# A change to a kernel

A Trainium2 kernel in Tile for eight cores. Each change is traced through the code before it is run; then its result is given, and at the end why.

## The inputs

From the reference program:

~~~python
D_MODEL = 1024
BATCH = 1
SEQ = 512
DEPTH = 1
D_MIX = D_MODEL
C_CONV = D_MIX // 4
C_POOL = D_MIX // 4
C_ATTN = D_MIX - C_CONV - C_POOL
DIFF_HEADS = 4
DIFF_HEAD_DIM = C_ATTN // (2 * DIFF_HEADS)
CONV_WIDTH = 31
POOL_WINDOWS = (2, 4, 8, 16)
POOL_GROUP = C_POOL // len(POOL_WINDOWS)
N_IN = 2 * C_CONV + C_POOL + 3 * C_ATTN
N_EXPERT_GROUPS = 4
EXPERTS_PER_GROUP = 4
N_EXPERTS = N_EXPERT_GROUPS * EXPERTS_PER_GROUP
D_EXPERT = D_MODEL // 4
MOE_TOP_K = 2
ATTN_BLOCK = 128
NORM_EPS = 1e-6
kernel_name = "hymba_conv_pool_diffattn_hmoe"
_drawn_inputs = setup_float32
def setup_float32(seed: int = 0) -> dict:
    key = jax.random.key(0)
    ks = iter(jax.random.split(key, 40))
    L = DEPTH
    def nrm(shape, scale):
        return jax.random.normal(next(ks), shape, jnp.float32) * scale
    def gain(shape):
        return 1.0 + nrm(shape, 0.02)
    return {
        "x": nrm((BATCH, SEQ, D_MODEL), 1.0),
        "attn_norm_g": gain((L, D_MODEL)),
        "w_in": nrm((L, D_MODEL, N_IN), D_MODEL ** -0.5),
        "conv_w": nrm((L, CONV_WIDTH, C_CONV), CONV_WIDTH ** -0.5),
        "conv_b": nrm((L, C_CONV), 0.02),
        "conv_ln_g": gain((L, C_CONV)),
        "conv_ln_b": nrm((L, C_CONV), 0.02),
        "conv_pw_w": nrm((L, C_CONV, C_CONV), C_CONV ** -0.5),
        "conv_pw_b": nrm((L, C_CONV), 0.02),
        "pool_w": nrm((L, len(POOL_WINDOWS), POOL_GROUP, POOL_GROUP), POOL_GROUP ** -0.5),
        "pool_scale": gain((L, C_POOL)),
        "q_norm_g": gain((L, DIFF_HEAD_DIM)),
        "k_norm_g": gain((L, DIFF_HEAD_DIM)),
        "lambda_q1": nrm((L, DIFF_HEAD_DIM), 0.1),
        "lambda_k1": nrm((L, DIFF_HEAD_DIM), 0.1),
        "lambda_q2": nrm((L, DIFF_HEAD_DIM), 0.1),
        "lambda_k2": nrm((L, DIFF_HEAD_DIM), 0.1),
        "attn_sub_norm_g": gain((L, 2 * DIFF_HEAD_DIM)),
        "w_out": nrm((L, D_MIX, D_MODEL), D_MIX ** -0.5),
        "ffn_norm_g": gain((L, D_MODEL)),
        "router_g_w": nrm((L, D_MODEL, N_EXPERT_GROUPS), D_MODEL ** -0.5),
        "router_g_b": nrm((L, N_EXPERT_GROUPS), 0.01),
        "router_e_w": nrm((L, D_MODEL, N_EXPERTS), D_MODEL ** -0.5),
        "router_e_b": nrm((L, N_EXPERTS), 0.01),
        "w_gate": nrm((L, N_EXPERTS, D_MODEL, D_EXPERT), D_MODEL ** -0.5),
        "w_up": nrm((L, N_EXPERTS, D_MODEL, D_EXPERT), D_MODEL ** -0.5),
        "w_down": nrm((L, N_EXPERTS, D_EXPERT, D_MODEL), D_EXPERT ** -0.5),
    }
def setup_float32(seed=0):
    import zlib
    import numpy as np
    out = dict(_drawn_inputs(seed))
    spreads = {}
    factors = {'conv_b': 4.198,
     'conv_ln_g': 26.146,
     'conv_ln_b': 25.375,
     'conv_pw_b': 18.929,
     'pool_scale': 21.121,
     'q_norm_g': 5.093,
     'k_norm_g': 4.612,
     'lambda_k1': 2.715,
     'attn_sub_norm_g': 17.171,
     'router_g_b': 64.0,
     'router_e_b': 54.403,
     'ffn_norm_g': 7.729}
    for name, (base, spread) in spreads.items():
        noise = np.random.default_rng([zlib.crc32(name.encode()), seed]).standard_normal(out[name].shape)
        drawn = base * np.exp(spread * noise) if base else spread * noise
        out[name] = __import__('jax').numpy.asarray(drawn.astype(out[name].dtype))
    for name, factor in factors.items():
        out[name] = (out[name] * factor).astype(out[name].dtype)
    return out
def setup_inputs():
    return {k: jnp.asarray(v).astype(jnp.bfloat16) for k, v in setup_float32(0).items()}
~~~

## The kernel

This version passes the check below. Parts that the changes do not touch are left out, as marked.

~~~python
import numpy as np
import ml_dtypes
import concourse.bass as bass
from concourse import mybir
BF = mybir.dt.bfloat16
F32 = mybir.dt.float32
FR = mybir.dt.float32r
AF = mybir.ActivationFunctionType
ALU = mybir.AluOpType
AX = mybir.AxisListType
ET = mybir.EngineType
EPS = 1e-6
NEG = -1.0e30
MESH = ("core_a", "core_b", "hbm")
def input_shard_spec():
    return {
        "w_gate": (None, MESH, None, None),
        "w_up": (None, MESH, None, None),
        "w_down": (None, MESH, None, None),
    }
def _core_constants():
    c = np.zeros((8, 128, 132), np.float32)
# ... lines 23 to 41 left out
def _sum_selectors():
    s = np.zeros((128, 4, 64), np.float32)
    for R in range(8):
        for i in range(16):
            for j in range(4):
                s[R * 16 + i, j, 16 * j + i] = 1.0
    return s.astype(ml_dtypes.bfloat16)
CHUNKS = ((0, 256), (256, 256), (512, 256), (768, 128), (896, 128))
def kernel(tc, ins, outs):
# ... lines 51 to 56 left out
    GROUPS = [list(range(8))]
# ... lines 58 to 61 left out
    ):
        def psum(tag, bufs, dtype=F32, shape=None):
            return pp.tile(shape or [128, 512], dtype, name=tag, tag=tag, bufs=bufs)
        def split(name, shape, src, eng=None):
            hi = sb.tile(shape, BF, name=name + "_h")
            lo = sb.tile(shape, BF, name=name + "_l")
            nc.scalar.copy(hi[:], src)
            (eng or nc.vector).tensor_tensor(lo[:], src, hi[:], ALU.subtract)
            return hi, lo
        early = tc.sbuf_pool(name="ea", bufs=1)
        ea = early.__enter__()
        x_sb = [ea.tile([128, 1024], BF, name=f"x{i}") for i in range(4)]
        wqkv = ea.tile([128, 8, 256], BF, name="wqkv")
        wcp = sb.tile([128, 8, 768], BF, name="wcp")
        x_own = sb.tile([128, 1024], BF, name="x_own")
        ident = sb.tile([128, 128], BF, name="ident")
        identf = sb.tile([128, 128], F32, name="identf")
        cst = sb.tile([128, 132], F32, name="cst")
        va = sb.tile([128, 128], BF, name="va")
        vb = sb.tile([128, 128], BF, name="vb")
        vec = sb.tile([128, 128], BF, name="vec")
        sgate = sb.tile([16, 256], BF, name="sgate")
        sel = sb.tile([128, 4, 64], BF, name="sel")
        w_out = sb.tile([128, 8, 1024], BF, name="w_out")
        w_pw = sb.tile([128, 2, 256], BF, name="w_pw")
        w_pool = sb.tile([128, 2, 128], BF, name="w_pool")
        wr = sb.tile([128, 8, 20], BF, name="wr")
        wrf = ea.tile([128, 8, 20], F32, name="wrf")
        wrh = sb.tile([128, 8, 20], BF, name="wrh")
        wrl = sb.tile([128, 8, 20], BF, name="wrl")
        rb = sb.tile([64, 20], BF, name="rb")
        wg = [sb.tile([128, 8, 256], BF, name=f"wg{e}") for e in range(2)]
        wu = [sb.tile([128, 8, 256], BF, name=f"wu{e}") for e in range(2)]
        e1_out = sb.tile([128, 8, 64], F32, name="e1_out")
        hfa = [sb.tile([128, 8, 4, 64], BF, name=f"hfa{i}") for i in range(2)]
        nla = sb.tile([128, 8, 64], F32, name="nla")
        gat = sb.tile([16, 8, 64], BF, name="gat")
        rs = [sb.tile([128, 4, w], BF, name=f"rs{c}") for c, (_, w) in enumerate(CHUNKS)]
        fin = [sb.tile([64, 8, 256], BF, name=f"fin{c}") for c in range(4)]
# ... lines 101 to 103 left out
        warm = sb.tile([128, 512], BF, name="warm")
# ... lines 105 to 128 left out
        def vec2(at, nm):
            nc.sync.dma_start(out=vec[at:at + 2, :], in_=ins[nm][0].rearrange("(k p) -> k p", p=128))
        def out_half(half):
            nc.sync.dma_start(out=w_out[:, 4 * half:4 * half + 4, :], in_=ins["w_out"][0, 512 * half:512 * half + 512, :].rearrange("(k p) n -> p k n", p=128))
        def pool_group(g):
            o = (g % 2) * 64
            nc.sync.dma_start(out=w_pool[o:o + 64, g // 2, o:o + 64], in_=ins["pool_w"][0, g, :, :])
# ... lines 136 to 157 left out
        def late_loads():
            for t in wg + wu:
                nc.vector.memset(t[:, 0, 0:1], 0.0)
            for e in range(2):
                nc.sync.dma_start(out=wg[e][:], in_=ins["w_gate"][0, e].rearrange("(k p) n -> p k n", p=128))
                nc.sync.dma_start(out=wu[e][:], in_=ins["w_up"][0, e].rearrange("(k p) n -> p k n", p=128))
        tabs = ea.tile([128, 512], F32, name="tabs")
        epst = sb.tile([128, 1], F32, name="epst")
        ones_bf = sb.tile([128, 128], BF, name="ones_bf")
        ones_f = sb.tile([128, 128], F32, name="ones_f")
        eps64 = sb.tile([128, 2, 128], BF, name="eps64")
        epsf = sb.tile([128, 128], F32, name="epsf")
        blkr = sb.tile([128, 128], FR, name="blkr")
        ones_r = sb.tile([128, 128], FR, name="ones_r")
        identc = sb.tile([128, 128], F32, name="identc")
        blk = sb.tile([128, 128], F32, name="blk")
        shift = sb.tile([128, 128], BF, name="shift")
        xT = sb.tile([128, 8, 544], BF, name="xT")
        gA = sb.tile([128, 8], F32, name="gA")
        gB = sb.tile([128, 16], F32, name="gB")
        vecT = sb.tile([128, 128], F32, name="vecT")
        wh = ea.tile([128, 8, 256], BF, name="wh")
        wl = ea.tile([128, 8, 256], BF, name="wl")
        wf = ea.tile([128, 8, 128], F32, name="wf")
        st = sb.tile([128, 5, 4], F32, name="st")
        d1 = ea.tile([128, 544], FR, name="d1")
        dg = ea.tile([128, 512], BF, name="dg")
        eps2 = sb.tile([128, 1], F32, name="eps2")
        v_sb = ea.tile([128, 4, 128], FR, name="v_sb")
        qh = ea.tile([128, 512], BF, name="qh")
        ql = ea.tile([128, 512], BF, name="ql")
        kh = ea.tile([128, 2, 2, 256], BF, name="kh")
        o_sb = sb.tile([128, 512], F32, name="o_sb")
        hw = ea.tile([128, 8, 96], F32, name="hw")
        rown = sb.tile([128, 96], F32, name="rown")
        cw = sb.tile([128, 62], BF, name="cw")
        diag = [sb.tile([128, 31, 128], BF, name=f"diag{h}") for h in range(2)]
        p0 = ea.tile([128, 2, 96], F32, name="p0")
        sA = ea.tile([128, 2, 96], F32, name="sA")
        sB = ea.tile([128, 2, 96], F32, name="sB")
        sC = ea.tile([128, 2, 96], F32, name="sC")
        sD = ea.tile([128, 2, 96], F32, name="sD")
        dsum = sb.tile([128, 2, 64], F32, name="dsum")
        hTo = [sb.tile([128, 8, 96], BF, name=f"hTo{q}") for q in range(2)]
        cen = sb.tile([128, 256], FR, name="cen")
        cenf = sb.tile([128, 256], F32, name="cenf")
        yb = sb.tile([128, 2, 64], FR, name="yb")
        xc, ec, mixP = (sb.tile([128, 2, 64], F32, name=n) for n in ("xc", "ec", "mixP"))
        xq = sb.tile([128, 2, 64], BF, name="xq")
        rl = sb.tile([128, 64], F32, name="rl")
        oa = sb.tile([128, 4, 64], F32, name="oa")
        oq = sb.tile([128, 4, 64], BF, name="oq")
        ol = sb.tile([128, 256], F32, name="ol")
        mixA = sb.tile([128, 4, 64], F32, name="mixA")
        mixA2 = [sb.tile([128, 4, 64], BF, name=f"mixA{q}") for q in range(2)]
        mixP2 = [sb.tile([128, 2, 64], BF, name=f"mixP{q}") for q in range(2)]
        mixC2 = [sb.tile([128, 2, 64], BF, name=f"mixC{q}") for q in range(2)]
        sc = sb.tile([128, 2, 64], FR, name="sc")
        w_pwr = sb.tile([128, 2, 256], FR, name="w_pwr")
        dpl = [sb.tile([128, 2, 64], BF, name=f"dpl{q}") for q in range(2)]
# ... lines 218 to 223 left out
        ) as cc:
            sm = cc.sems
            def send(at, dst, src, **pat):
                inc = cc.remote_dma_broadcast_einops(dst, src, remote_sem=sm[at], **pat)
                cc.wait_inc(sm[at], inc, acquire=[dst])
# ... lines 229 to 231 left out
            def cols(t, n, w):
                return t.rearrange("p (k o) -> p k o", o=1).to_broadcast([128, n, w])
            trs = {}
            def xpose(i):
                trs[i] = psum("tr", 2, BF, [128, 8, 128])
                for k in range(8):
                    nc.tensor.transpose(trs[i][:, k, :], x_sb[i][:, 128 * k:128 * k + 128], ident[:])
            def xevac(i):
                nc.vector.tensor_copy(xT[:, :, 32 + 128 * i:160 + 128 * i], trs[i][:])
            def fill(n):
                for _ in range(n):
                    nc.tensor.matmul(fz[:, 0:128], lhsT=warm[:, 0:128], rhs=warm[:, 0:128], start=True, stop=True)
            sqk = diag[1][:, 0:8, :].rearrange("p j n -> p (j n)")
            sqj = diag[0][:, 0:8, :]
            def rowsum_act(i):
                nc.scalar.activation(sqj, x_sb[i][:].rearrange("p (k n) -> p k n", k=8), AF.Square, accum_out=st[:, 1, i:i + 1])
            def rowsum_3():
                nc.vector.tensor_tensor_reduce(sqk, x_sb[3][:], x_sb[3][:], 1.0, 0.0, ALU.mult, ALU.add, st[:, 1, 3:4])
            def rowsum_dve(i):
                nc.vector.tensor_scalar(dg[:, 128 * i:128 * i + 128], identf[:], st[:, 1, i:i + 1], None, op0=ALU.mult)
                nc.vector.tensor_scalar(st[:, 0, i:i + 1], st[:, 1, i:i + 1], 1024.0 * EPS, None, op0=ALU.add)
            def qkproj(h, q, ks):
                if q == 0 and 0 in ks:
                    qk[h] = psum("mm", 3)
                for k in ks:
                    nc.tensor.matmul(qk[h][:, 0:256], lhsT=(wh, wl)[q][:, k, 0:128], rhs=xT[:, k, 32 + 256 * h:288 + 256 * h], start=(k == 0 and q == 0), stop=(k == 7 and q == 1))
            def vproj(q, i, ks=range(8)):
                for k in ks:
                    nc.tensor.matmul(zv[:, 128 * i:128 * i + 128], lhsT=xT[:, k, 32 + 128 * i:160 + 128 * i], rhs=(wh, wl)[q][:, k, 128:256], start=(q == 0 and i == 0 and k == 0), stop=(q == 1 and k == 7), skip_group_check=True)
            def vout():
                nc.vector.tensor_tensor(v_sb[:], zv[:].rearrange("p (i d) -> p i d", i=4), cols(st[:, 2, :], 4, 128), ALU.mult)
            nrm = {}
            def qk_sq(h):
                sq = wk.tile([128, 256], FR, name="sq")
                nc.scalar.activation(sq[:], qk[h][:, 0:256], AF.Square)
                nrm[h] = sq
            def qk_ssm(h):
                ssm = psum("ms", 2)
                for q in range(2):
                    nc.tensor.matmul(ssm[:, 0:256], lhsT=eps64[:, q, :], rhs=dg[:, 256 * h:256 * h + 256], start=(q == 0), stop=False)
                nc.tensor.matmul(ssm[:, 0:256], lhsT=blkr[:], rhs=nrm[h][:], start=False, stop=True)
                rr = wk.tile([128, 256], F32, name="rr")
                nc.scalar.activation(rr[:], ssm[:, 0:256], AF.Ln, bias=eps2[:], scale=1.0 / 64)
                nc.scalar.activation(rr[:], rr[:], AF.Exp, scale=-0.5)
                nrm[h] = rr
            def qk_n(h):
                hs = slice(256 * h, 256 * h + 256)
                qn = wk.tile([128, 256], F32, name="qn")
                nc.vector.scalar_tensor_tensor(qn[:], qk[h][:, 0:256], gB[:, 8:9], nrm[h][:], ALU.mult, ALU.mult)
                nrm[h] = qn
            def qk_hl(h):
                hs = slice(256 * h, 256 * h + 256)
                nc.scalar.copy(qh[:, hs], nrm[h][:])
                nc.vector.tensor_tensor(ql[:, hs], nrm[h][:], qh[:, hs], ALU.subtract)
            ks_p = {}
            def qk_shift(h):
                hs = slice(256 * h, 256 * h + 256)
                ksp = psum("ms", 2)
                nc.tensor.matmul(ksp[:, 0:256], lhsT=shift[:], rhs=qh[:, hs], start=True, stop=True)
                nc.tensor.matmul(ksp[:, 256:512], lhsT=shift[:], rhs=ql[:, hs], start=True, stop=True, skip_group_check=True)
                ks_p[h] = ksp
            def qk_k(h):
                nc.scalar.copy(kh[:, :, h, :], ks_p[h][:].rearrange("p (q t) -> p q t", q=2))
            def vrstd():
                nc.scalar.activation(st[:, 2, :], st[:, 0, :], AF.Ln, scale=1.0 / 1024)
                nc.scalar.activation(st[:, 2, :], st[:, 2, :], AF.Exp, scale=-0.5)
            def diag_rows(i):
                nc.scalar.activation(d1[:, 32 + 128 * i:160 + 128 * i], identf[:], AF.Copy, scale=st[:, 0, i:i + 1])
            att = {}
            def att_s(i):
                n = 128 * (i + 1)
                S = psum("mm", 3)
                khf = kh[:].rearrange("p q h t -> p q (h t)")
                qs = slice(128 * i, 128 * i + 128)
                nc.tensor.matmul(S[:, 0:n], lhsT=qh[:, qs], rhs=khf[:, 0, 0:n], start=True, stop=False)
                nc.tensor.matmul(S[:, 0:n], lhsT=qh[:, qs], rhs=khf[:, 1, 0:n], start=False, stop=False)
                nc.tensor.matmul(S[:, 0:n], lhsT=ql[:, qs], rhs=khf[:, 0, 0:n], start=False, stop=True)
                att[i] = S
            def att_m(i):
                n = 128 * (i + 1)
                ss = att[i]
                mx = wk.tile([128, 4], F32, name="mx", bufs=4)
                nc.vector.tensor_tensor_reduce(ss[:, 0:n], att[i][:, 0:n], tabs[:, 512 - n:512], 1.0, 3.0e38, ALU.add, ALU.min, mx[:, 0:1])
                att[i] = (ss, mx)
            def att_p(i):
                n = 128 * (i + 1)
                ss, mx = att[i]
                P = ea.tile([128, n], FR, name=f"P{i}")
                nc.scalar.activation(P[:, 0:n], ss[:, 0:n], AF.Exp, bias=mx[:, 0:1], scale=-1.0, accum_out=mx[:, 1:2])
                att[i] = (P, mx)
            def att_d(i):
                P, mx = att[i]
                D = ea.tile([128, 128], FR, name=f"D{i}")
                nc.vector.reciprocal(mx[:, 2:3], mx[:, 1:2])
                nc.vector.tensor_scalar(D[:], identc[:], mx[:, 2:3], None, op0=ALU.mult)
                att[i] = (P, D)
            def att_t(i):
                P, D = att[i]
                tp = [psum("tr", 2, F32, [128, 4, 128])]
                if i == 3:
                    tp.append(psum("mm", 3, F32, [128, 4, 128]))
                for b in range(i + 1):
                    nc.tensor.matmul(tp[b // 2 if i == 3 else 0][:, b, :], lhsT=P[:, 128 * b:128 * b + 128], rhs=D[:], start=True, stop=True, skip_group_check=True)
                att[i] = tp
            pT = ea.tile([128, 4, 512], FR, name="pT")
            def att_e(i):
                tp = att[i]
                to = lambda b, n: pT[:, b:b + n, 128 * i:128 * i + 128]
                if i < 2:
                    nc.vector.tensor_copy(to(0, i + 1), tp[0][:, 0:i + 1, :])
                elif i == 2:
                    nc.scalar.copy(to(0, 3), tp[0][:, 0:3, :])
                else:
                    nc.scalar.copy(to(0, 2), tp[0][:, 0:2, :])
                    nc.vector.tensor_copy(to(2, 2), tp[1][:, 2:4, :])
            def att_o(half):
                o = oT[half]
                for b in range(2 * half + 2):
                    at = max(128 * b, 256 * half)
                    nc.tensor.matmul(o[:, at - 256 * half:256], lhsT=v_sb[:, b, :], rhs=pT[:, b, at:256 * half + 256], start=(b == 0), stop=(b == 2 * half + 1), skip_group_check=True)
            lp = sb.tile([128, 2], F32, name="lp")
            le = sb.tile([128, 2], F32, name="le")
            coef = sb.tile([128, 1], F32, name="coef")
            subg = sb.tile([128, 1], F32, name="subg")
            uc = {}
            def conv_h():
                nc.gpsimd.tensor_tensor(hw[:], xT[:, :, bass.ds(gpid * 64, 96)], cols(gA[:], 8, 96), ALU.mult)
                nc.gpsimd.tensor_copy(hTo[0][:], hw[:])
                nc.gpsimd.tensor_tensor(hTo[1][:], hw[:], hTo[0][:], ALU.subtract)
            def conv_vec():
                vpt = psum("ms", 2, BF, [128, 1024])
                nc.tensor.transpose(vpt[:, 0:128], vec[:], ident[:])
                nc.vector.tensor_copy(vecT[:], vpt[:, 0:128])
                nc.vector.tensor_copy(cw[:], vecT[:, 16:78])
            def conv_diag(h, js):
                n = len(js)
                src = cw[:].rearrange("p (j h) -> p j h", h=2)[:, js[0]:js[0] + n, h:h + 1].to_broadcast([128, n, 128])
                nc.gpsimd.affine_select(out=diag[h][:, js[0]:js[0] + n, :], in_=src, pattern=[[0, n], [-1, 128]], compare_op=ALU.is_equal, fill=0.0, base=0, channel_multiplier=1)
            def conv_rstd():
                msx = psum("ms", 2)
                nc.tensor.matmul(msx[:, 0:96], lhsT=ones_r[:], rhs=d1[:, bass.ds(tpid * 64, 96)], start=True, stop=True)
                uc["msx"] = msx
            def rown_act():
                nc.scalar.activation(rown[:], uc["msx"][:, 0:96], AF.Ln, scale=1.0 / 1024)
                nc.scalar.activation(rown[:], rown[:], AF.Exp, scale=-0.5)
            def conv_ag(t, ks=range(8)):
                nm = "ag" if t > 1 else "av"
                if t % 2 == 0 and 0 in ks:
                    uc[nm] = psum("mm", 3)
                o = 96 * t
                for k in ks:
                    for q in range(2):
                        nc.tensor.matmul(uc[nm][:, o:o + 96], lhsT=wcp[:, k, 128 * t:128 * t + 128], rhs=hTo[q][:, k, :], start=(t % 2 == 0 and k == 0 and q == 0), stop=(k == 7 and q == 1), skip_group_check=True)
            def conv_pp(t):
                if t == 0:
                    uc["pp"] = psum("mm", 3)
                for k in range(8):
                    for q in range(2):
                        nc.tensor.matmul(uc["pp"][:, 96 * t + 16:96 * t + 96], lhsT=wcp[:, k, 512 + 128 * t:640 + 128 * t], rhs=hTo[q][:, k, 16:96], start=(t == 0 and k == 0 and q == 0), stop=(k == 7 and q == 1), skip_group_check=True)
            def rb3(n):
                return rown[:].rearrange("p (o t) -> p o t", o=1).to_broadcast([128, n, 96])
            agn = ea.tile([128, 2, 96], F32, name="agn")
            eg = ea.tile([128, 2, 96], F32, name="eg")
            uf = ea.tile([128, 2, 96], F32, name="uf")
            u = [sb.tile([128, 2, 96], BF, name=f"u{q}") for q in range(2)]
            def conv_sig():
                gv = uc["ag"][:, 192:384].rearrange("p (a t) -> p a t", a=2)
                nc.vector.tensor_tensor(agn[:], gv, rb3(2), ALU.mult)
                nc.vector.tensor_scalar(eg[:], agn[:], -43.0, None, op0=ALU.max)
                nc.scalar.activation(eg[:], eg[:], AF.Exp, scale=-1.0)
                nc.scalar.activation(eg[:], eg[:], AF.Ln, bias=1.0)
                nc.scalar.activation(eg[:], eg[:], AF.Exp, scale=-1.0)
            def conv_sig2():
                nc.vector.tensor_tensor(eg[:], eg[:], rb3(2), ALU.mult)
            ov = e1_out[:].rearrange("p (h m) t -> p h m t", m=2)
            ta = [sb.tile([128, 64], F32, name=f"ta{q}") for q in range(2)]
            def conv_taps_dve(js):
                for j in js:
                    w1 = vecT[:, 17 + 2 * j:18 + 2 * j]
                    if j < 2:
                        nc.vector.tensor_scalar(ta[j][:], uf[:, 1, 2 + j:66 + j], w1, vecT[:, 79:80] if j == 0 else None, op0=ALU.mult, **({"op1": ALU.add} if j == 0 else {}))
                    else:
                        nc.vector.scalar_tensor_tensor(ta[j % 2][:], uf[:, 1, 2 + j:66 + j], w1, ta[j % 2][:], ALU.mult, ALU.add)
            def conv_u():
                nc.vector.tensor_tensor(uf[:], uc["av"][:, 0:192].rearrange("p (a t) -> p a t", a=2), eg[:], ALU.mult)
                nc.scalar.copy(u[0][:], uf[:])
                conv_taps_dve(range(0, 2))
                nc.vector.tensor_tensor(u[1][:], uf[:], u[0][:], ALU.subtract)
            NDT = 10
            def conv_taps(t, js=range(31)):
                cp = uc[f"cp{t}"] = psum("mm", 3)
                for q in range(2):
                    for j in js:
                        nc.tensor.matmul(cp[:, 0:64], lhsT=diag[t][:, j, :], rhs=u[q][:, t, 2 + j:66 + j], start=(j == js[0] and q == 0), stop=(j == 30 and q == 1), skip_group_check=True)
            def centre(s2):
                if s2 == 0:
                    uc["xcp"] = psum("ms", 2)
                for t in range(2):
                    nc.tensor.matmul(uc["xcp"][:, 64 * t:64 * t + 64], lhsT=cen[:, (t != s2) * 128:(t != s2) * 128 + 128], rhs=yb[:, s2, :], start=(t == 0 and s2 == 0), stop=(s2 == 1), skip_group_check=True)
            with tc.manual_schedule(engines={ET.PE, ET.Activation, ET.DVE, ET.Pool}):
                wps = psum("mm", 3)
                for _ in range(8):
                    nc.tensor.matmul(wps[:], lhsT=warm[:, 0:128], rhs=warm[:], start=True, stop=True)
                nc.vector.memset(epst[:], EPS)
# ... lines 436 to 447 left out
                nc.vector.memset(xT[:, :, 0:32], 0.0)
                nc.vector.tensor_scalar(d1[:, 0:32], ones_f[:, 0:32], 1.0 / 128, None, op0=ALU.mult)
                nc.vector.memset(shift[:], 0.0)
                nc.vector.tensor_copy(identf[:], ident[:])
                nc.vector.tensor_scalar(shift[:, 0:64], identf[:, 64:128], -0.125, None, op0=ALU.mult)
                nc.vector.tensor_scalar(cenf[:, 0:128], identf[:], 1.0, -1.0 / 256, op0=ALU.mult, op1=ALU.add)
                nc.gpsimd.iota(tabs[:], pattern=[[-1, 512]], base=384, channel_multiplier=1, allow_small_or_imprecise_dtypes=True)
                nc.gpsimd.affine_select(out=tabs[:], in_=tabs[:], pattern=[[-1, 512]], compare_op=ALU.is_ge, fill=-NEG, base=384, channel_multiplier=1)
                vps = psum("ms", 2, BF, [128, 1024])
                nc.tensor.transpose(vps[:, 0:128], va[:], ident[:])
                nc.vector.tensor_copy(gA[:], vps[:, 0:8])
                xpose(0)
# ... lines 460 to 462 left out
                def w_hi(k):
                    if k < 6:
                        nc.scalar.activation(wh[:, k, 0:128], wqkv[:, k, 0:128], AF.Copy, scale=gA[:, k:k + 1])
                def w_lo(k):
                    nc.vector.scalar_tensor_tensor(wl[:, k, 0:128], wqkv[:, k, 0:128], gA[:, k:k + 1], wh[:, k, 0:128], ALU.mult, ALU.subtract)
# ... lines 468 to 495 left out
                vpb = psum("ms", 2, BF, [128, 1024])
                nc.tensor.transpose(vpb[:, 0:128], vb[:], ident[:])
                nc.vector.tensor_copy(gB[:], vpb[:, 0:16])
                nc.vector.tensor_tensor(lp[:, 0:1], gB[:, 9:10], gB[:, 10:11], ALU.mult)
# ... lines 500 to 507 left out
                nc.vector.tensor_copy(cen[:], cenf[:])
                nc.vector.tensor_scalar(tabs[:], tabs[:], cst[:, 0:1], None, op0=ALU.mult)
                vproj(0, 0)
                qk_ssm(1)
                vproj(0, 1)
                qk_shift(0)
                qk_n(1)
# ... lines 515 to 517 left out
                qk_hl(1)
                vproj(0, 2)
                att_s(0)
                att_s(1)
                att_m(0)
                att_m(1)
                vproj(0, 3, range(0, 4))
                qk_shift(1)
                vproj(0, 3, range(4, 8))
                nc.scalar.activation(le[:], lps[:, 0:2], AF.Exp)
                for i in range(3):
                    diag_rows(i)
                qk_k(1)
                nc.vector.scalar_tensor_tensor(coef[:], le[:, 0:1], 0.2, le[:, 1:2], ALU.add, ALU.subtract)
                nc.vector.scalar_tensor_tensor(coef[:], coef[:], cst[:, 2:3], cst[:, 1:2], ALU.mult, ALU.add)
                nc.vector.tensor_scalar(identc[:], identf[:], coef[:], None, op0=ALU.mult)
                conv_vec()
                nc.vector.tensor_scalar(subg[:], vecT[:, 88:89], 0.8, None, op0=ALU.mult)
                for js in (range(0, 16), range(16, 31)):
                    conv_diag(0, js)
                conv_diag(1, range(NDT, 31))
                nc.gpsimd.tensor_copy(w_pwr[:], w_pw[:])
                vproj(1, 0)
                att_s(2)
                att_p(0)
                att_p(1)
                vrstd()
                diag_rows(3)
                att_m(2)
                att_d(0)
                att_s(3)
                conv_rstd()
                att_p(2)
                rown_act()
                att_m(3)
                att_d(1)
                att_d(2)
                att_p(3)
                vproj(1, 1)
                att_t(0)
                att_e(0)
                vproj(1, 2)
                vproj(1, 3)
                att_t(1)
                att_d(3)
# ... lines 563 to 577 left out
                send(0, e1_out[:], o_sb[:].rearrange("p (s t) -> p s t", s=8), rearrange="R p S t -> S p R t")
                nc.gpsimd.tensor_tensor(wrf[:], wr[:], cols(vecT[:, 8:16], 8, 20), ALU.mult)
                nc.gpsimd.tensor_copy(wrh[:], wrf[:])
                nc.gpsimd.tensor_tensor(wrl[:], wrf[:], wrh[:], ALU.subtract)
# ... lines 582 to 586 left out
                conv_pp(1)
                nc.vector.tensor_tensor(p0[:, :, 16:96], uc["pp"][:, 0:192].rearrange("p (a t) -> p a t", a=2)[:, :, 16:96], rown[:, 16:96].rearrange("p (o t) -> p o t", o=1).to_broadcast([128, 2, 80]), ALU.mult)
                nc.gpsimd.tensor_tensor(sA[:, :, 18:96], p0[:, :, 18:96], p0[:, :, 17:95], ALU.add)
                nc.gpsimd.tensor_tensor(sB[:, :, 20:96], sA[:, :, 20:96], sA[:, :, 18:94], ALU.add)
                nc.gpsimd.tensor_tensor(sC[:, 1, 24:96], sB[:, 1, 24:96], sB[:, 1, 20:92], ALU.add)
                nc.gpsimd.tensor_tensor(sD[64:128, 1, 32:96], sC[64:128, 1, 32:96], sC[64:128, 1, 24:88], ALU.add)
                icn = cst[:, 4:132].rearrange("p (a b) -> p a b", a=2)
                nc.gpsimd.tensor_tensor(dsum[0:64, 0, :], sA[0:64, 0, 32:96], icn[0:64, 0, :], ALU.mult)
# ... lines 595 to 600 left out
                fz = psum("tr", 2)
                x1p = [psum("acc", 1), psum("tr", 2)]
                x1v = [p[:, 0:256].rearrange("p (k t) -> p k t", k=4) for p in x1p]
                def x1(k):
                    return x1v[k // 4][:, k % 4, :]
                def mix_out(m, hl, at, qs=range(2)):
                    for k, q in ((k, q) for q in qs for k in range(8)):
                        nc.tensor.matmul(x1(k), lhsT=w_out[:, m, 128 * k:128 * k + 128], rhs=hl[q][:, at, :], start=False, stop=False, skip_group_check=True)
                nc.vector.tensor_tensor(oa[:], ov[:, :, 0, :], ov[:, :, 1, :], ALU.add)
                nc.scalar.activation(oq[:], oa[:], AF.Square)
                conv_taps_dve(range(2, NDT))
                nc.vector.tensor_tensor(ta[0][:], ta[0][:], ta[1][:], ALU.add)
                conv_taps(0)
                ops = psum("ms", 2)
                nc.tensor.matmul(ops[:, 0:256], lhsT=ones_bf[:], rhs=oq[:], start=True, stop=True)
                nc.scalar.activation(ol[:], ops[:, 0:256], AF.Ln, bias=epst[:], scale=1.0 / 128)
                nc.scalar.activation(ol[:], ol[:], AF.Exp, scale=-0.5)
                nc.vector.tensor_scalar(yb[:, 0, :], uc["cp0"][:, 0:64], vecT[:, 78:79], None, op0=ALU.add)
                nc.vector.scalar_tensor_tensor(mixA[:], oa[:], subg[:], ol[:].rearrange("p (h t) -> p h t", h=4), ALU.mult, ALU.mult)
                nc.scalar.copy(mixA2[0][:], mixA[:])
                conv_taps(1, range(NDT, 31))
                nc.vector.tensor_tensor(yb[:, 1, :], uc["cp1"][:, 0:64], ta[0][:], ALU.add)
                nc.vector.tensor_tensor(mixA2[1][:], mixA[:], mixA2[0][:], ALU.subtract)
                for k in range(8):
                    nc.tensor.matmul(x1(k), lhsT=x_own[:, 128 * k:128 * k + 128], rhs=ident[:, 0:64], start=(k % 4 == 0), stop=False, skip_group_check=True)
                centre(0)
                centre(1)
                mix_out(4, mixA2, 0, qs=(0,))
                xcv = uc["xcp"][:, 0:128].rearrange("p (a b) -> p a b", a=2)
                nc.scalar.activation(xq[:], xcv, AF.Square)
                vp = psum("mm", 3)
                for t in range(2):
                    nc.tensor.matmul(vp[:, 0:64], lhsT=ones_bf[:], rhs=xq[:, t, :], start=(t == 0), stop=(t == 1))
                ypp = psum("mm", 3)
                for t in range(2):
                    for q in range(2):
                        nc.tensor.matmul(ypp[:, 64 * t:64 * t + 64], lhsT=w_pool[:, t, :], rhs=dpl[q][:, t, :], start=(t == 0 and q == 0), stop=(q == 1), skip_group_check=True)
                mix_out(4, mixA2, 0, qs=(1,))
                mix_out(5, mixA2, 1)
                nc.scalar.activation(rl[:], vp[:, 0:64], AF.Ln, bias=epst[:], scale=1.0 / 256)
                nc.scalar.activation(rl[:], rl[:], AF.Exp, scale=-0.5)
                for t in range(2):
                    nc.vector.tensor_scalar(xc[:, t, :], xcv[:, t, :], vecT[:, 80 + t:81 + t], None, op0=ALU.mult)
                nc.vector.tensor_tensor(mixP[:], ypp[:, 0:128].rearrange("p (a b) -> p a b", a=2), cols(vecT[:, 86:88], 2, 64), ALU.mult)
                nc.gpsimd.tensor_copy(mixP2[0][:], mixP[:])
                nc.vector.tensor_tensor(xc[:], xc[:], rl[:].rearrange("p (o t) -> p o t", o=1).to_broadcast([128, 2, 64]), ALU.mult)
                for t in range(2):
                    nc.vector.tensor_scalar(ec[:, t, :], xc[:, t, :], vecT[:, 82 + t:83 + t], -43.0, op0=ALU.add, op1=ALU.max)
                nc.gpsimd.tensor_tensor(mixP2[1][:], mixP[:], mixP2[0][:], ALU.subtract)
                for t in range(2):
# ... lines 651 to 657 left out
                mix_out(2, mixP2, 0)
                mix_out(3, mixP2, 1, qs=(0,))
                for t in range(2):
                    nc.vector.scalar_tensor_tensor(sc[:, t, :], xc[:, t, :], vecT[:, 82 + t:83 + t], ec[:, t, :], ALU.add, ALU.mult)
                pwp = [psum("ms", 2), psum("mm", 3)]
                for k in range(2):
                    for t in range(2):
                        nc.tensor.matmul(pwp[t][:, 0:64], lhsT=w_pwr[:, k, 128 * t:128 * t + 128], rhs=sc[:, k, :], start=(k == 0), stop=(k == 1))
                nc.scalar.activation(mixC2[0][:, 0, :], pwp[0][:, 0:64], AF.Identity, bias=vecT[:, 84:85])
                nc.vector.tensor_scalar(mixC2[0][:, 1, :], pwp[1][:, 0:64], vecT[:, 85:86], None, op0=ALU.add)
                for t in (0, 1):
                    nc.vector.scalar_tensor_tensor(mixC2[1][:, t, :], pwp[t][:, 0:64], vecT[:, 84 + t:85 + t], mixC2[0][:, t, :], ALU.add, ALU.subtract)
                mix_out(3, mixP2, 1, qs=(1,))
                for m in range(2):
                    for k in range(8):
                        nc.tensor.matmul(x1(k), lhsT=w_out[:, m, 128 * k:128 * k + 128], rhs=mixC2[0][:, m, :], start=False, stop=False, skip_group_check=True)
                for b in range(2):
                    for m in range(2):
                        for k in range(4 * b, 4 * b + 4):
                            nc.tensor.matmul(x1(k), lhsT=w_out[:, m, 128 * k:128 * k + 128], rhs=mixC2[1][:, m, :], start=False, stop=(m == 1), skip_group_check=True)
            early.__exit__(None, None, None)
            late = tc.sbuf_pool(name="la", bufs=1)
            la = late.__enter__()
            wd = [la.tile([128, 2, 1024], BF, name=f"wd{e}") for e in range(2)]
# ... lines 682 to 685 left out
            xh = la.tile([128, 8, 64], BF, name="xh")
            xl = la.tile([128, 8, 64], BF, name="xl")
            xsq = [la.tile([128, 4, 64], BF, name=f"xsq{i}") for i in range(2)]
            xg = [sb.tile([128, 4, 64], BF, name=f"xg{i}") for i in range(2)]
            nps = psum("ms", 2)
            for i in range(2):
                nc.scalar.activation(xsq[1 - i][:], x1v[1 - i], AF.Square)
                nc.vector.tensor_tensor(xg[i][:], x1v[i], cols(vecT[:, 8 + 4 * i:12 + 4 * i], 4, 64), ALU.mult)
                send(1 + i, hfa[i][:], xg[i][:], repeat="R p k t -> S p R k t")
            for k in (4, 5, 6, 7, 0, 1, 2, 3):
                nc.tensor.matmul(nps[:, 0:64], lhsT=ones_bf[:], rhs=xsq[k // 4][:, k % 4, :], start=(k == 4), stop=(k == 3), skip_group_check=True)
            for k in (4, 5, 6, 7, 0, 1, 2, 3):
                nc.tensor.matmul(nps[0:64, 64:65], lhsT=xsq[k // 4][:, k % 4, :], rhs=ones_bf[:, 0:1], start=False, stop=(k == 3), skip_group_check=True)
            for i in range(2):
                ks = slice(4 * i, 4 * i + 4)
                nc.scalar.copy(xh[:, ks, :], x1v[i])
                nc.vector.tensor_tensor(xl[:, ks, :], x1v[i], xh[:, ks, :], ALU.subtract)
            nl = sb.tile([128, 64], F32, name="nl")
            nlc = sb.tile([64, 1], F32, name="nlc")
            nc.scalar.activation(nl[:], nps[:, 0:64], AF.Ln, bias=epst[:], scale=1.0 / 1024)
            nc.scalar.activation(nl[:], nl[:], AF.Exp, scale=-0.5)
            send(4, nla[:], nl[:], repeat="R p t -> S p R t")
            nc.scalar.activation(nlc[:], nps[0:64, 64:65], AF.Ln, bias=epst[0:64, :], scale=1.0 / 1024)
            nc.scalar.activation(nlc[:], nlc[:], AF.Exp, scale=-0.5)
            lg = psum("ms", 2)
            fps = [psum("acc", 1), psum("tr", 2)]
            def resid(q):
                for k in range(8):
                    nc.tensor.matmul(fps[k // 4][0:64, 128 * (k % 4):128 * (k % 4) + 128], lhsT=(xh, xl)[q][:, k, :], rhs=ident[:], start=(k % 4 == 0 and q == 0), stop=False, skip_group_check=True)
            def logits(n, part, w):
                for k in range(8):
                    nc.tensor.matmul(lg[0:64, 0:20], lhsT=part[:, k, :], rhs=w[:, k, :], start=(n == 0 and k == 0), stop=(n == 2 and k == 7), skip_group_check=True)
            for n, (part, w) in enumerate(((xh, wrh), (xh, wrl), (xl, wrh))):
                if n < 2:
                    logits(n, part, w)
            resid(0)
            gates = sb.tile([64, 16], BF, name="gates")
            def router():
                lo = sb.tile([64, 20], F32, name="lo")
                nc.vector.scalar_tensor_tensor(lo[:], lg[0:64, 0:20], nlc[:], rb[:], ALU.mult, ALU.add)
                r8 = sb.tile([64, 16], F32, name="r8")
                nc.vector.reduce_max(r8[:, 0:1], lo[:, 0:4], axis=AX.X)
                nc.vector.tensor_scalar(r8[:, 1:2], r8[:, 0:1], -1.0, None, op0=ALU.mult)
                gex = sb.tile([64, 4], F32, name="gex")
                nc.scalar.activation(gex[:], lo[:, 0:4], AF.Exp, bias=r8[:, 1:2], accum_out=r8[:, 2:3])
                pen = sb.tile([64, 4], F32, name="pen")
                nc.vector.tensor_scalar(pen[:], lo[:, 0:4], r8[:, 0:1], NEG, op0=ALU.is_lt, op1=ALU.mult)
                lm = sb.tile([64, 4, 4], F32, name="lm")
                nc.vector.tensor_tensor(lm[:], lo[:, 4:20].rearrange("p (g e) -> p g e", g=4), pen[:].rearrange("p (g o) -> p g o", o=1).to_broadcast([64, 4, 4]), ALU.add)
                lm2 = lm[:].rearrange("p g e -> p (g e)")
                m8 = sb.tile([64, 8], F32, name="m8")
                nc.vector.max(m8[:], lm2)
                nc.vector.tensor_scalar(r8[:, 3:4], m8[:, 0:1], -1.0, None, op0=ALU.mult)
                ee = sb.tile([64, 16], F32, name="ee")
                nc.scalar.activation(ee[:], lm2, AF.Exp, bias=r8[:, 3:4])
                gu = sb.tile([64, 16], F32, name="gu")
                nc.vector.scalar_tensor_tensor(gu[:], lm2, m8[:, 1:2], ee[:], ALU.is_ge, ALU.mult, accum_out=r8[:, 4:5])
                nc.vector.tensor_tensor(r8[:, 5:6], r8[:, 4:5], r8[:, 2:3], ALU.mult)
                nc.vector.reciprocal(r8[:, 6:7], r8[:, 5:6])
                nc.vector.tensor_scalar(gates[:], gu[:], r8[:, 6:7], None, op0=ALU.mult)
            gbc = []
            pend = []
# ... lines 748 to 750 left out
            if True:
                for e in range(2):
                    for ft in range(2):
                        gp = psum("mm", 3)
                        up = psum("mm", 3)
                        early_gate = e == 0 and ft == 0
                        for kk, (w, p), ks in ([(kk, wp, range(4 * kk, 4 * kk + 4)) for kk in range(2) for wp in ((wg, gp), (wu, up))] if early_gate else [(1, wp, range(8)) for wp in ((wg, gp), (wu, up))]):
                            for k in ks:
                                nc.tensor.matmul(p[:], lhsT=w[e][:, k, 128 * ft:128 * ft + 128], rhs=hfa[k // 4][:, :, k % 4, :], start=(k == 0), stop=(k == 7))
                                if early_gate and w is wu and k == 5:
                                    gtp = psum("ms", 2, BF, [128, 8, 128])
                                    nc.tensor.transpose(gtp[0:16, 0, 0:64], gates[:], ident[0:64, 0:64])
                                    gT = sb.tile([16, 64], BF, name="gT")
                                    nc.vector.tensor_copy(gT[:], gtp[0:16, 0, 0:64])
                                    send(3, gat[:], gT[:], repeat="R e t -> S e R t")
                            if early_gate and kk == 0 and w is wg:
                                logits(2, xl, wrh)
                                router()
                            if early_gate and kk == 0 and w is wu:
                                resid(1)
                            if e == 0 and ft == 1 and w is wg:
                                for q in range(2):
                                    gb = psum("ms", 2)
                                    nc.tensor.matmul(gb[:], lhsT=sgate[:, 128 * q:128 * q + 128], rhs=gat[:].rearrange("e r t -> e (r t)"), start=True, stop=True)
                                    gbps.append(gb)
                        sg = la.tile([128, 512], BF, name="sg", tag="sg", bufs=2)
                        gn = la.tile([128, 512], F32, name="gn", tag="gn", bufs=2)
                        nc.vector.tensor_tensor(gn[:], gp[:], nlf, ALU.mult)
                        nc.scalar.activation(sg[:], gn[:], AF.Silu)
                        for gb in gbps:
                            gs = la.tile([128, 512], BF, name=f"gbc{len(gbc)}")
                            nc.vector.tensor_tensor(gs[:], gb[:], nlf, ALU.mult)
                            gbc.append(gs)
                        gbps.clear()
                        pend.append((e, ft, sg, up))
                        if e == 0 and ft == 0:
                            continue
                        for e_, ft_, sg, up in pend:
                            sgg = la.tile([128, 512], BF, name="sgg", tag="sgg", bufs=2)
                            nc.vector.tensor_tensor(sgg[:], sg[:], gbc[e_][:], ALU.mult)
                            a = la.tile([128, 4, 128], BF, name=f"act{e_}{ft_}")
# ... lines 792 to 796 left out
            def down(c, mid=None):
                at, w = CHUNKS[c]
                ysb = la.tile([128, 4, w], BF, name=f"ysb{w}", tag=f"ysb{w}", bufs=2)
                yps = [psum("mm", 3) for _ in range(2)]
                order = [(n, j) for n in range(4) for j in range(4)] if c == 0 else [(n, j) for j in range(4) for n in range(4)]
                for at_, (n, j) in enumerate(order):
                    if at_ == 4 and mid is not None:
                        collect(mid)
                    nc.tensor.matmul(yps[j // 2][:, w * (j % 2):w * (j % 2) + w], lhsT=act[n][:, j, :], rhs=wd[n // 2][:, n % 2, at:at + w], start=(n == 0 and j % 2 == 0), stop=(n == 3), skip_group_check=True)
                for jj in range(2):
                    eng = nc.vector.tensor_copy if jj else nc.scalar.copy
                    eng(ysb[:, 2 * jj:2 * jj + 2, :], yps[jj][:, 0:2 * w].rearrange("p (a b) -> p a b", a=2))
                send(5 + c, rs[c][:], ysb[:], rearrange="R (S i) j d -> S (R i) j d")
            def collect(c):
                fp = fps[c // 2][0:64, 256 * (c % 2):256 * (c % 2) + 256]
                for r in range(len(CHUNKS)):
                    at, w = CHUNKS[r]
                    if at // 256 == c:
                        for j in range(4):
                            nc.tensor.matmul(fp[:, at % 256:at % 256 + w], lhsT=sel[:, j, :], rhs=rs[r][:, j, :], start=False, stop=(j == 3), skip_group_check=True)
                fo = wk.tile([64, 256], BF, name="fo")
                nc.vector.tensor_copy(fo[:], fp)
                send(5 + len(CHUNKS) + c, fin[c][:], fo[:], repeat="R p d -> S p R d")
                nc.sync.dma_start(out=out[0, :, 256 * c:256 * c + 256].rearrange("(r t) d -> t r d", t=64), in_=fin[c][:])
# ... lines 821 to 825 left out
            for c in range(2, 4):
                collect(c)
            keep.__exit__(None, None, None)
            late.__exit__(None, None, None)
~~~

## The check

Each version is built for the chip and then run in the instruction-level simulator with its race detector on. The run must end, and the outputs must be finite and agree with the reference within bounds. A version can fail by a data race, a semaphore race, a deadlock, NaN or inf, wrong values, a read of memory that it has not written, or a refusal by the build. The simulator fills memory that was never written with NaN and refuses most reads of bytes that still belong to an earlier tile. Tile gives a tile its slot at its first write; tiles of one tag take their slots in the order in which the code first writes them, while other ready work may be reordered; a deadlock over slots is found when the kernel is built.

## Change 1, to the kernel above

~~~diff
--- before.py
+++ after.py
@@ -418,9 +418,11 @@
                 conv_taps_dve(range(0, 2))
                 nc.vector.tensor_tensor(u[1][:], uf[:], u[0][:], ALU.subtract)
             NDT = 10
-            def conv_taps(t, js=range(31)):
-                cp = uc[f"cp{t}"] = psum("mm", 3)
-                for q in range(2):
+            def conv_taps(t, js=range(31), qs=range(2)):
+                if 0 in qs:
+                    uc[f"cp{t}"] = psum("mm", 3)
+                cp = uc[f"cp{t}"]
+                for q in qs:
                     for j in js:
                         nc.tensor.matmul(cp[:, 0:64], lhsT=diag[t][:, j, :], rhs=u[q][:, t, 2 + j:66 + j], start=(j == js[0] and q == 0), stop=(j == 30 and q == 1), skip_group_check=True)
             def centre(s2):
@@ -531,13 +533,13 @@
                 nc.vector.scalar_tensor_tensor(coef[:], le[:, 0:1], 0.2, le[:, 1:2], ALU.add, ALU.subtract)
                 nc.vector.scalar_tensor_tensor(coef[:], coef[:], cst[:, 2:3], cst[:, 1:2], ALU.mult, ALU.add)
                 nc.vector.tensor_scalar(identc[:], identf[:], coef[:], None, op0=ALU.mult)
+                vproj(1, 0)
                 conv_vec()
                 nc.vector.tensor_scalar(subg[:], vecT[:, 88:89], 0.8, None, op0=ALU.mult)
                 for js in (range(0, 16), range(16, 31)):
                     conv_diag(0, js)
                 conv_diag(1, range(NDT, 31))
                 nc.gpsimd.tensor_copy(w_pwr[:], w_pw[:])
-                vproj(1, 0)
                 att_s(2)
                 att_p(0)
                 att_p(1)
@@ -610,21 +612,23 @@
                 nc.scalar.activation(oq[:], oa[:], AF.Square)
                 conv_taps_dve(range(2, NDT))
                 nc.vector.tensor_tensor(ta[0][:], ta[0][:], ta[1][:], ALU.add)
-                conv_taps(0)
+                conv_taps(0, qs=(0,))
+                conv_taps(0, range(0, 16), (1,))
                 ops = psum("ms", 2)
                 nc.tensor.matmul(ops[:, 0:256], lhsT=ones_bf[:], rhs=oq[:], start=True, stop=True)
+                conv_taps(0, range(16, 31), (1,))
                 nc.scalar.activation(ol[:], ops[:, 0:256], AF.Ln, bias=epst[:], scale=1.0 / 128)
                 nc.scalar.activation(ol[:], ol[:], AF.Exp, scale=-0.5)
-                nc.vector.tensor_scalar(yb[:, 0, :], uc["cp0"][:, 0:64], vecT[:, 78:79], None, op0=ALU.add)
                 nc.vector.scalar_tensor_tensor(mixA[:], oa[:], subg[:], ol[:].rearrange("p (h t) -> p h t", h=4), ALU.mult, ALU.mult)
                 nc.scalar.copy(mixA2[0][:], mixA[:])
+                nc.vector.tensor_scalar(yb[:, 0, :], uc["cp0"][:, 0:64], vecT[:, 78:79], None, op0=ALU.add)
                 conv_taps(1, range(NDT, 31))
                 nc.vector.tensor_tensor(yb[:, 1, :], uc["cp1"][:, 0:64], ta[0][:], ALU.add)
                 nc.vector.tensor_tensor(mixA2[1][:], mixA[:], mixA2[0][:], ALU.subtract)
+                centre(0)
+                centre(1)
                 for k in range(8):
                     nc.tensor.matmul(x1(k), lhsT=x_own[:, 128 * k:128 * k + 128], rhs=ident[:, 0:64], start=(k % 4 == 0), stop=False, skip_group_check=True)
-                centre(0)
-                centre(1)
                 mix_out(4, mixA2, 0, qs=(0,))
                 xcv = uc["xcp"][:, 0:128].rearrange("p (a b) -> p a b", a=2)
                 nc.scalar.activation(xq[:], xcv, AF.Square)
@@ -709,16 +713,16 @@
             nc.scalar.activation(nlc[:], nlc[:], AF.Exp, scale=-0.5)
             lg = psum("ms", 2)
             fps = [psum("acc", 1), psum("tr", 2)]
-            def resid(q):
+            def resid():
                 for k in range(8):
-                    nc.tensor.matmul(fps[k // 4][0:64, 128 * (k % 4):128 * (k % 4) + 128], lhsT=(xh, xl)[q][:, k, :], rhs=ident[:], start=(k % 4 == 0 and q == 0), stop=False, skip_group_check=True)
+                    nc.tensor.matmul(fps[k // 4][0:64, 128 * (k % 4):128 * (k % 4) + 128], lhsT=xh[:, k, :], rhs=ident[:], start=(k % 4 == 0), stop=False, skip_group_check=True)
             def logits(n, part, w):
                 for k in range(8):
                     nc.tensor.matmul(lg[0:64, 0:20], lhsT=part[:, k, :], rhs=w[:, k, :], start=(n == 0 and k == 0), stop=(n == 2 and k == 7), skip_group_check=True)
             for n, (part, w) in enumerate(((xh, wrh), (xh, wrl), (xl, wrh))):
                 if n < 2:
                     logits(n, part, w)
-            resid(0)
+            resid()
             gates = sb.tile([64, 16], BF, name="gates")
             def router():
                 lo = sb.tile([64, 20], F32, name="lo")
@@ -766,8 +770,6 @@
                             if early_gate and kk == 0 and w is wg:
                                 logits(2, xl, wrh)
                                 router()
-                            if early_gate and kk == 0 and w is wu:
-                                resid(1)
                             if e == 0 and ft == 1 and w is wg:
                                 for q in range(2):
                                     gb = psum("ms", 2)
~~~

### Trace

1. The diff in its own order.
 a. `conv_taps` gains `qs=range(2)`. The tile `psum("mm", 3)` is taken only if `0 in qs`, otherwise `uc[f"cp{t}"]` is reused.
 b. `vproj(1, 0)` moves ahead of `conv_vec()`, `subg`, the three `conv_diag` calls and the `w_pwr` copy. It touches `zv`, `xT` and `wl[:, k, 128:256]`.
 c. `conv_taps(0)` is cut into three calls, with the `ops` matmul (tag "ms") between the second and third. The write of `yb[:, 0, :]` moves below `mixA` and `mixA2[0]`.
 d. `centre(0)` and `centre(1)` (tag "ms", tile `xcp`) move above the `x_own` matmuls into `x1p`.
 e. `resid` loses its argument. Only `xh` is added to `fps`, and the `resid(1)` call goes.

2. Does the split of `conv_taps(0)` keep one accumulation group? Trips by hand, `cp0[:, 0:64]`:
 - First call, `qs=(0,)`, `js=range(31)`. At q=0, j=0, `start=(j == js[0] and q == 0)` is True; j=15 and j=30 have start False, and stop is False because q is 0. That is 31 matmuls.
 - Second call, `range(0, 16)`, `(1,)`. `0 in qs` is False, so `cp = uc["cp0"]`. At j=0, `j == js[0]` holds but q is 1, so start is False; j=15 has start and stop False.
 - Third call, `range(16, 31)`, `(1,)`. j=16 equals js[0] but q is 1, so start is False; j=30 with q=1 gives stop True.
 In total 62 matmuls, one start, one stop, the same (q, j) order as before. The name `uc["cp0"]` is set by the first call before the others read it.

3. Can the `ops` matmul disturb the open `cp0` group? It has `start=True`, and the Trainium skill's PSUM page says a first matmul clears the written bits of its whole 2 KiB bank over the quadrants written. `ops` comes from tag "ms" and `cp0` from tag "mm". Each is a full 128x512 fp32 tile, which is one bank, and both are live, so they occupy different banks. The bits of `cp0` survive, and q=1 taps go on adding.

4. The other call, `conv_taps(1, range(NDT, 31))`, uses the default `qs=range(2)`. `0 in range(2)` is True, so a new "mm" tile is taken. q=0, j=10 starts, and q=1, j=30 stops. Unchanged.

5. Does the earlier `ops` create a cycle between engines? Schedule order per engine:
 - PE: cp0 taps (47 matmuls), `ops`, 15 taps, cp1 taps, centre.
 - DVE: `oa`, taps, `ta[0]` sum, `mixA`, `yb[:, 0, :]`, `yb[:, 1, :]`, `mixA2[1]`.
 - ACT: `oq`, `ol` Ln, `ol` Exp, `mixA2[0]`.
 `ops` waits on `oq`, which waits on `oa`, ahead of every DVE item here. `mixA` waits on the Exp, which waits on `ops`. `yb[:, 0, :]` waits on the third tap call, which waits on nothing of `mixA`. All edges point backwards in the code, so no cycle forms.

6. Slots. The "mm" order is still cp0, cp1, `vp`, `ypp`. With three slots, `ypp` reuses the slot of cp0, whose last reader is `yb[:, 0, :]`, now after `mixA` but still far ahead of `ypp` in the code. `vp` reuses the slot of the tile before cp0. The "ms" order is still `ops`, then `xcp`; `xcp` follows `ops` with two slots, so it needs only the tile before `ops` to be released. No first-write order changes.

7. Are `centre` inputs ready at their new place? `centre(0)` reads `yb[:, 0, :]`, `centre(1)` reads `yb[:, 1, :]`; both lines stand above. For s2=0, t=0 start is True; t=1 has start False on columns 64:128, where bits were just cleared, so it overwrites. s2=1 adds to both and stops. `x_own` writes `x1p`, tags "acc" and "tr", so it cannot touch the bank of `xcp`.

8. Does `mix_out(4, mixA2, 0, qs=(0,))` still come after the starts in `x1p`? Yes: the `x_own` loop gives start at k=0 (bank of `x1p[0]`) and k=4 (`x1p[1]`), and it stands directly above that call. `mixA2[0]` is written earlier by `nc.scalar.copy`. The square into `xq` reads `xcv` after `centre(1)`, as needed.

9. `vproj(1, 0)` earlier: who writes `wl[:, k, 128:256]`? That writer is in left-out lines. The calls it jumps over write `vpt`, `vecT`, `cw`, `subg`, `diag` and `w_pwr`; none writes `wl`, `xT` or `zv`. A writer above the old place is therefore above the new one too. Its start condition needs q == 0, so with q=1 it never starts and adds to columns 0:128 of `zv`. `vproj(0, 0)` to `vproj(0, 3)` are all above, so no later start clears those bits. `zv` and `vpt` are separate tiles, and the "ms" order is not affected. On PE the transpose of `vec` merely waits behind eight matmuls that depend only on earlier code.

10. `resid()`: k=0 and k=4 start, one per bank of `fps`; k=1 to 3 and 5 to 7 find cleared bits and overwrite. Every column 0:512 of both banks over 64 partitions is written. `collect` has `start=False`, so it adds to these values, and its last matmuls carry the stop. No printed call with an argument remains: both `resid(0)` and `resid(1)` are altered by the diff.

11. Which waits went with `resid(1)`? It read `xl` and `ident` and wrote `fps`. `xl` is still read by `logits(2, xl, wrh)`, after its DVE write. `fps` still takes its "acc" and "tr" slots at the `resid()` place, after the last reads of `x1v`. The `collect` matmuls run on the same engine, whose matmuls complete in program order by the Trainium skill's TensorE page. No ordering was supplied by the removed block alone.

12. What does dropping `xl` cost in value? The residual term becomes bf16(x1) instead of about fp32 x1, an error of at most about 2^-9 of |x1|, or 0.2%. The sum then leaves through `fo`, which is BF, with a rounding of the same relative size. Expert partial sums already travel in `ysb`, also BF. Does it feed the routing, where a small error could flip an expert? No: `logits` keeps all three products, including `(xl, wrh)`. The RMS statistics use `xsq`, and the expert inputs use `xg`, both from `x1v`. The extra error therefore stays additive and of the order of one output rounding. A large x1 cancelled by the expert sum would magnify it only on single elements.

13. Weighing. No name lacks a writer, no operand changes type or memory, no slot order changes, and no cycle appears. The bounds of the check are not printed, so the numeric loss of step 12 is the main remaining risk; wrong values would be the way to fail. The riskiest new access is the `cp0` accumulation resumed after `ops`, closed by `start=(j == js[0] and q == 0)` and the separate "ms" bank. The forecast is that this version passes.

Verdict before the run: it passes the check (chance of passing: 91 in 100).

### Result

The version passed the check.

## Why change 1 passed

A near version read memory that it had not written, or went out of bounds:

~~~text
concourse.bass_interp.WorkerFailure: Worker process crashed during simulation: 1 (exit code 1), 2 (exit code 1), 3 (exit code 1), 4 (exit code 1), 5 (exit code 1), 6 (exit code 1), 7 (exit code 1), 8 (exit code 1)
Worker 1 raised RuntimeError: Attempt to read data for sbuf tensor cw_230 (id: 77) accessed memory that's uninitialized
(The other workers' errors are in this exception's `raised`, and on stderr.)
~~~

From that version to this one:

~~~diff
--- before.py
+++ after.py
@@ -534,11 +534,11 @@
                 nc.vector.scalar_tensor_tensor(coef[:], coef[:], cst[:, 2:3], cst[:, 1:2], ALU.mult, ALU.add)
                 nc.vector.tensor_scalar(identc[:], identf[:], coef[:], None, op0=ALU.mult)
+                vproj(1, 0)
+                conv_vec()
+                nc.vector.tensor_scalar(subg[:], vecT[:, 88:89], 0.8, None, op0=ALU.mult)
                 for js in (range(0, 16), range(16, 31)):
                     conv_diag(0, js)
                 conv_diag(1, range(NDT, 31))
                 nc.gpsimd.tensor_copy(w_pwr[:], w_pw[:])
-                vproj(1, 0)
-                conv_vec()
-                nc.vector.tensor_scalar(subg[:], vecT[:, 88:89], 0.8, None, op0=ALU.mult)
                 att_s(2)
                 att_p(0)
~~~

The easiest place to break was the move around `conv_vec()`. That helper is where `cw` is written in the printed code: `nc.vector.tensor_copy(cw[:], vecT[:, 16:78])`. `conv_diag` reads it on Pool through `src = cw[:].rearrange(...)`. Inside `tc.manual_schedule(engines={ET.PE, ET.Activation, ET.DVE, ET.Pool})` the dependency comes from the traced order: a read gets an edge only to writes traced before it.

This change lifts only `vproj(1, 0)`, so the order is `vproj(1, 0)`, `conv_vec()`, `subg`, then the `conv_diag` calls. The `cw` write still precedes its three reads, and Tile orders DVE before Pool.

The near version put `vproj(1, 0)`, `conv_vec()` and `subg` after the `conv_diag` calls and the `w_pwr` copy. `affine_select` then read `cw` with no earlier write, and the message names that tensor: `sbuf tensor cw_230` "accessed memory that's uninitialized". The deciding rule, that a read must follow its write in the code, comes from the code and the message together.

The other edits hold too: the split taps keep one `start` (j=0, q=0) and one `stop` (j=30, q=1) over 62 matmuls, and `resid()` still starts both `fps` banks. The run passed with the `xl` residual term dropped.

On a chip. No chip run of this version is shown, and a pass in the simulator leaves that open.

The trace in hindsight. The forecast was right. The nearest risk, `cw` read before `conv_vec()`, was touched only in step 9, which lists `cw` among the jumped-over writes but never checks that `conv_diag` still follows its writer; step 13 names the `cp0` accumulation as riskiest instead. Step 2 counts correctly: 31 + 16 + 15 = 62 matmuls.

The engine lists of step 5 match the code. Step 12 is false in "an error of at most about 2^-9 of |x1|, or 0.2%": bf16 keeps 8 significant bits, so rounding to nearest can cost up to about 2^-8, or 0.4%. Its comparison with the rounding of `fo`, which is also BF, still holds.

Step 9 rested on left-out lines for the writer of `wl[:, k, 128:256]`. The result settles that doubt and the numeric doubt of step 12 for these inputs.

To carry over. When calls are moved past one another in a manually scheduled block, check for each buffer that the helper writing it still stands above every call that reads it, here `conv_vec()` above `conv_diag`.
